# A change to a kernel

A Trainium2 kernel in Tile. Each change is traced through the code before it is run; then its result is given, and at the end why.

## The inputs

From the reference program:

~~~python
D_MODEL = 2048
BATCH = 1
SEQ = 256
DEPTH = 1
GRID_W = 64
EPS = 1e-6
ROPE_THETA = 10000.0
DA_HEADS = 4
DA_HEAD_DIM = 128
DA_WIDTH = DA_HEADS * 2 * DA_HEAD_DIM
Q_BLOCK = 128
NA_HEADS = 8
NA_HEAD_DIM = 128
NA_WIDTH = NA_HEADS * NA_HEAD_DIM
NA_KH_MAX = 8
NA_KW = 16
D_FF = 4 * D_MODEL
N_BRANCHES = 2
IN_SPLITS = [DA_WIDTH, DA_WIDTH, DA_WIDTH, NA_WIDTH, NA_WIDTH, NA_WIDTH, N_BRANCHES * D_MODEL]
IN_COLS = sum(IN_SPLITS)
kernel_name = "hybrid_diffattn_neighattn_gated_encoder"
_drawn_inputs = setup_inputs
def setup_inputs(seed: int = 0) -> dict:
    key = jax.random.key(seed)
    ks = jax.random.split(key, 20)
    f32 = jnp.float32
    def nrm(k, shape, scale):
        return jax.random.normal(k, shape, f32) * scale
    def gain(k, n):
        return 1.0 + 0.05 * jax.random.normal(k, (DEPTH, n), f32)
    return {
        "x": jax.random.normal(ks[0], (BATCH, SEQ, D_MODEL), f32),
        "w_in": nrm(ks[1], (DEPTH, D_MODEL, IN_COLS), D_MODEL ** -0.5),
        "w_branch_a": nrm(ks[2], (DEPTH, DA_WIDTH, D_MODEL), DA_WIDTH ** -0.5),
        "w_branch_b": nrm(ks[3], (DEPTH, NA_WIDTH, D_MODEL), NA_WIDTH ** -0.5),
        "w_out": nrm(ks[4], (DEPTH, D_MODEL, D_MODEL), D_MODEL ** -0.5),
        "norm_mix_pre": gain(ks[5], D_MODEL),
        "norm_mix_post": gain(ks[6], D_MODEL),
        "norm_mlp_pre": gain(ks[7], D_MODEL),
        "norm_mlp_post": gain(ks[8], D_MODEL),
        "lam_q1": nrm(ks[9], (DEPTH, DA_HEAD_DIM), 0.1),
        "lam_k1": nrm(ks[10], (DEPTH, DA_HEAD_DIM), 0.1),
        "lam_q2": nrm(ks[11], (DEPTH, DA_HEAD_DIM), 0.1),
        "lam_k2": nrm(ks[12], (DEPTH, DA_HEAD_DIM), 0.1),
        "subln_w": gain(ks[13], 2 * DA_HEAD_DIM),
        "na_rpb": nrm(ks[14], (DEPTH, NA_HEADS, 2 * NA_KH_MAX - 1, 2 * NA_KW - 1), 0.1),
        "w_up": nrm(ks[15], (DEPTH, D_MODEL, D_FF), D_MODEL ** -0.5),
        "w_down": nrm(ks[16], (DEPTH, D_FF, D_MODEL), D_FF ** -0.5),
    }
def setup_inputs(seed=0):
    import zlib
    import numpy as np
    out = dict(_drawn_inputs(seed))
    spreads = {}
    factors = {'na_rpb': 3.514}
    for name, (base, spread) in spreads.items():
        noise = np.random.default_rng([zlib.crc32(name.encode()), seed]).standard_normal(out[name].shape)
        drawn = base * np.exp(spread * noise) if base else spread * noise
        out[name] = __import__('jax').numpy.asarray(drawn.astype(out[name].dtype))
    for name, factor in factors.items():
        out[name] = (out[name] * factor).astype(out[name].dtype)
    return out
~~~

## The kernel

This version passes the check below.

~~~python
from contextlib import ExitStack, nullcontext
from functools import partial
import numpy as np
import concourse.bass as bass
import concourse.tile as tile
from concourse import mybir
from concourse.masks import make_identity
from concourse._compat import with_exitstack
F32 = mybir.dt.float32
F32R = mybir.dt.float32r
AF = mybir.ActivationFunctionType
ALU = mybir.AluOpType
AX = mybir.AxisListType
P = 128
D = 2048
T = 256
KD = D // P
DFF = 4 * D
HD = 128
EPS = 1e-6
LAMBDA_INIT = 0.8 - 0.6 * float(np.exp(-0.3 * 0))
SCALE = HD**-0.5
GRID_W = 64
NA_KW = 16
NEG = -1e30
NMM = 4
QA, KA, VA, QN, KN, VN, GA, GB = 0, 1024, 2048, 3072, 4096, 5120, 6144, 8192
TC = dict(schedule_with_timeline_sim=True)
@with_exitstack
def encoder_layer(ctx: ExitStack, tc: tile.TileContext, a, out):
    nc = tc.nc
    PSUM = bass.MemoryType.PSUM
    const = ctx.enter_context(tc.tile_pool(name="const", bufs=1))
    pages = ctx.enter_context(tc.tile_pool(name="pages", bufs=27))
    wp = ctx.enter_context(tc.tile_pool(name="wp", bufs=3))
    tmp = ctx.enter_context(tc.tile_pool(name="tmp", bufs=6))
    tiny = ctx.enter_context(tc.tile_pool(name="tiny", bufs=8))
    dram = ctx.enter_context(tc.tile_pool(name="dram", bufs=1, space=bass.MemoryType.DRAM))
    mm = ctx.enter_context(tc.tile_pool(name="mm", bufs=NMM, space=PSUM))
    ms = ctx.enter_context(tc.tile_pool(name="ms", bufs=8 - NMM, space=PSUM))
    def page(shape, dt, name):
        return pages.tile(shape, dt, tag="pg", name=name)
    def t1k(name):
        return tmp.tile([P, T], F32, tag="t1k", name=name)
    def t2k(name, dt=F32):
        return tmp.tile([P, 2, T], dt, tag="t2k", name=name, bufs=7)
    def bank(name, big=False):
        if big:
            return mm.tile([P, 512], F32, tag="mm", name=name)
        return ms.tile([P, 512], F32, tag="ms", name=name)
    def small(w, name):
        return tiny.tile([P, w], F32, tag=f"s{w}", name=name)
    def junk512(n):
        return tmp.tile([P, 2, T], F32, tag="t2k", name=n, bufs=7)
    def along_tokens(r, b, name):
        ps = bank(f"{name}_p")
        for t in range(2):
            dg = t1k(f"{name}_d{t}")
            nc.vector.tensor_scalar_mul(dg[:, :P], ident, r[:, t : t + 1])
            nc.tensor.matmul(ps[:, t * P : (t + 1) * P], ones, dg[:, :P], start=True, stop=True)
        nc.scalar.copy(b, ps[:, :T])
    def inv_rms(ss, n, name, r=None):
        w = ss.shape[1]
        ms_ = small(w, f"{name}_m")
        nc.vector.tensor_scalar(ms_, ss, 1.0 / n, EPS, op0=ALU.mult, op1=ALU.add)
        if r is None:
            r = small(w, f"{name}_r")
        nc.gpsimd.tensor_tensor(r, ms_, expo[:, :w], op=ALU.pow)
        return r
    last_load = [None]
    def load(src, k0, nk, c0, cw, name):
        raw = wp.tile([P, nk, cw], F32, tag="raw", name=f"{name}_w")
        view = src[k0 * P : (k0 + nk) * P, c0 : c0 + cw].rearrange("(k p) c -> p k c", p=P)
        last_load[0] = nc.sync.dma_start(raw, view).ins
        return raw
    def split(raw, name, pieces=2, after=(), then=None):
        _, nk, cw = raw.shape
        hi = wp.tile([P, nk, cw], F32R, tag="hi", name=f"{name}_h")
        lo = wp.tile([P, nk, cw], F32R, tag="lo", name=f"{name}_l")
        for s in range(pieces):
            part = (
                (slice(None), slice(s * nk // pieces, (s + 1) * nk // pieces))
                if nk > 1
                else (slice(None), slice(None), slice(s * cw // pieces, (s + 1) * cw // pieces))
            )
            with ExitStack() as order:
                for ins in after[s] if after else ():
                    order.enter_context(tc.issue_after(ins))
                nc.scalar.copy(hi[part], raw[part])
                nc.vector.tensor_sub(lo[part], raw[part], hi[part].bitcast(F32))
            if then:
                for k in range(s * nk // pieces, (s + 1) * nk // pieces):
                    then(k)
        return hi, lo
    def weight(src, k0, nk, c0, cw, name, after=()):
        return split(load(src, k0, nk, c0, cw, name), name, after=after)
    g_pre = const.tile([P, KD], F32, name="g_pre")
    nc.scalar.dma_start(g_pre, a["g_mix_pre"])
    ident = const.tile([P, P], F32, name="ident")
    make_identity(nc, ident)
    expo = const.tile([P, 4], F32, name="expo")
    nc.gpsimd.memset(expo, -0.5)
    ones = const.tile([P, P], F32, name="ones")
    nc.gpsimd.memset(ones, 1.0)
    xT = [page([P, 4, T], F32, f"xT{i}") for i in range(4)]
    first = [wp.tile([P, 4, 512], F32, tag="raw", name=f"first{i}_w") for i in range(3)]
    fv = [
        a["w_in"][i * 4 * P : (i + 1) * 4 * P, QA : QA + 512].rearrange("(k p) c -> p k c", p=P)
        for i in range(3)
    ]
    for k in range(4):
        nc.sync.dma_start(first[0][:, k], fv[0][:, k])
        nc.sync.dma_start(xT[0][:, k], a["xT"][:, k])
    for i in range(1, 4):
        for h in range(2):
            ks = slice(h * 2, h * 2 + 2)
            if i < 3:
                nc.sync.dma_start(first[i][:, ks], fv[i][:, ks])
            last_load[0] = nc.sync.dma_start(
                xT[i][:, ks], a["xT"][:, i * 4 + h * 2 : i * 4 + h * 2 + 2]
            ).ins
    g_mlp = const.tile([P, KD], F32, name="g_mlp")
    subln = const.tile([P, 2], F32, name="subln")
    cosT = const.tile([P, T], F32, name="cosT")
    sinT = const.tile([P, T], F32, name="sinT")
    lq = t2k("lq").rearrange("p a (b d) -> p (a b) d", d=HD)
    mask = const.tile([P, GRID_W], F32, name="mask")
    def small_inputs():
        nc.sync.dma_start(cosT, a["cosT"])
        nc.sync.dma_start(sinT, a["sinT"])
        for i, n in enumerate(("lam_q1", "lam_k1", "lam_q2", "lam_k2")):
            nc.sync.dma_start(lq[:, i], a[n].partition_broadcast(P))
        nc.sync.dma_start(subln, a["subln"])
        nc.sync.dma_start(mask, a["mask"])
        nc.sync.dma_start(g_mlp, a["g_mlp_pre"])
    pending = []
    chores = []
    pace = [1]
    def advance(n):
        if chores:
            with tc.issue_after(last_load[0]):
                chores.pop(0)()
        for _ in range(n):
            if pending:
                g = pending.pop(0)
                if next(g, None):
                    pending.append(g)
    def wgroup(src, c0, act, nk, evac, name, first=(), hook=None, mid=None, after={}, k_first=False, inner=None):
        ps = [bank(f"{name}_p{b}", True) for b in range(4)]
        def product(b, k, w):
            hi, lo = w
            cs = slice(b * P, (b + 1) * P)
            mv = act(k)
            nc.tensor.matmul(ps[b], hi[:, k % 4, cs], mv, start=(k == 0), stop=False)
            nc.tensor.matmul(
                ps[b][:, :T], lo[:, k % 4, cs], mv[:, :T], start=False, stop=(k == nk - 1)
            )
        for ch in range(nk // 4):
            ks = range(ch * 4, ch * 4 + 4)
            order = hook(ch) if hook else None
            advance(pace[0])
            if ch < len(first):
                w = split(
                    first[ch], f"{name}_{ch}", 4 if ch == 0 else 2, then=lambda k: x_part(ch * 4 + k)
                )
            else:
                w = weight(src, ch * 4, 4, c0, 512, f"{name}_{ch}", [after.get(ch, ())] * 2)
            if k_first and ch == 0:
                last = None
                for k in ks:
                    last = (inner(k) if inner else None) or last
                    with tc.issue_after(last) if last else nullcontext():
                        for b in range(4):
                            product(b, k, w)
            else:
                for b in range(4):
                    for k in ks:
                        product(b, k, w)
                    if ch == nk // 4 - 1:
                        if mid and b == 0:
                            mid()
                        evac(b, ps[b])
    def agroup(src, c0, stat, nk, evac, name, tail=1, between=None):
        ps = [bank(f"{name}_p{t}", True) for t in range(2)]
        def product(t, k, w):
            hi, lo = w
            sh, sl = stat(k, t)
            nc.tensor.matmul(ps[t], sh, hi[:, k % 4], start=(k == 0), stop=False)
            nc.tensor.matmul(ps[t], sh, lo[:, k % 4], start=False, stop=False)
            nc.tensor.matmul(ps[t], sl, hi[:, k % 4], start=False, stop=(k == nk - 1))
        n = nk // 4
        for ch in range(n - tail):
            advance(pace[0])
            w = weight(src, ch * 4, 4, c0, 512, f"{name}_{ch}")
            for t in range(2):
                for k in range(ch * 4, ch * 4 + 4):
                    product(t, k, w)
        advance(pace[0])
        ws = [weight(src, ch * 4, 4, c0, 512, f"{name}_{ch}") for ch in range(n - tail, n)]
        for t in range(2):
            last = None
            for i, k in enumerate(range((n - tail) * 4, nk)):
                if t and between:
                    last = between(i) or last
                with tc.issue_after(last) if last else nullcontext():
                    product(t, k, ws[i // 4])
            evac(t, ps[t])
    def halves(ps, name):
        r = t1k(f"{name}_r")
        nc.scalar.copy(r, ps[:, T:])
        s = t1k(f"{name}_s")
        nc.vector.tensor_add(s, ps[:, :T], r)
        return s
    hT = [page([P, 2, 512], F32R, f"hT{i}") for i in range(8)]
    def x_part(k):
        src = xT[k // 4][:, k % 4]
        d = hT[k // 2][:, k % 2]
        g = g_pre[:, k : k + 1]
        nc.scalar.activation(d[:, :T], src, AF.Copy, scale=g)
        nc.vector.scalar_tensor_tensor(
            d[:, T:], src, g, d[:, :T].bitcast(F32), op0=ALU.mult, op1=ALU.subtract
        )
    hmov = lambda k: hT[k // 2][:, k % 2]
    hstat = lambda k, t: (
        hT[k // 2][:, k % 2, t * P : (t + 1) * P],
        hT[k // 2][:, k % 2, T + t * P : T + (t + 1) * P],
    )
    rx = const.tile([P, 2], F32, name="rx")
    rxb = const.tile([P, T], F32, name="rxb")
    rxs = const.tile([P, 2], F32, name="rxs")
    lam = const.tile([P, 1], F32, name="lam")
    subs = const.tile([P, 2], F32, name="subs")
    bias = []
    NR = 7
    W = 2 * GRID_W - 1
    skew = dram.tile([8 * NR, GRID_W, W], F32, name="skew")
    ssx = const.tile([P, 8], F32, name="ssx")
    xp = []
    def x_rows(i):
        xt = page([P, 2, 512], F32, f"x_{i}")
        nc.sync.dma_start(
            xt, a["x"].rearrange("(t p) c -> p t c", p=P)[:, :, i * 512 : (i + 1) * 512]
        )
        xp.append(xt)
    def x_squares(i):
        for t in range(2):
            j = junk512("jx0").rearrange("p a b -> p (a b)")
            nc.scalar.activation(
                j, xp[i][:, t], AF.Square, accum_out=ssx[:, t * 4 + i : t * 4 + i + 1]
            )
    def row_scales():
        sx = small(2, "sx")
        nc.vector.tensor_reduce(sx, ssx.rearrange("p (t h) -> p t h", h=4), axis=AX.X, op=ALU.add)
        inv_rms(sx, D, "rx", rx)
        along_tokens(rx, rxb, "rxb")
        nc.vector.tensor_scalar_mul(rxs, rx, SCALE)
        nc.vector.tensor_mul(cosT, cosT, rxb)
        nc.vector.tensor_mul(sinT, sinT, rxb)
    def head_constants():
        lv = t2k("lv")
        lpv = lv[:, 0].rearrange("p (c d) -> p c d", c=2)
        nc.vector.tensor_mul(lpv, lq[:, 0::2], lq[:, 1::2])
        ls = small(2, "ls")
        nc.vector.tensor_reduce(ls, lpv, axis=AX.X, op=ALU.add)
        le = small(2, "le")
        nc.scalar.activation(le, ls, AF.Exp)
        nc.vector.scalar_tensor_tensor(
            lam, le[:, 0:1], LAMBDA_INIT, le[:, 1:2], op0=ALU.add, op1=ALU.subtract
        )
        nc.vector.tensor_scalar_mul(subs, subln, 1.0 - LAMBDA_INIT)
    def skew_write(h):
        nc.sync.dma_start(
            skew[h * NR : (h + 1) * NR].rearrange("r c j -> c r j"),
            a["rpbp"][h].partition_broadcast(GRID_W),
        )
    def position_bias(j):
        bt = page([P, 2, 6, GRID_W], F32, f"bias{j}")
        for hh in range(2):
            h = j * 2 + hh
            for rr in range(2):
                v = skew[h * NR : (h + 1) * NR]
                o = v.offset + (1 - rr) * GRID_W * W + GRID_W - 1
                src = bass.AP(v.tensor, o, [[W - 1, GRID_W], [GRID_W * W, 6], [1, GRID_W]])
                nc.sync.dma_start(bt[rr * 64 : (rr + 1) * 64, hh], src)
            nc.vector.tensor_add(
                bt[:, hh], bt[:, hh], mask.unsqueeze(1).to_broadcast([P, 6, GRID_W])
            )
        bias.append(bt)
    def prelude(ch):
        if ch == 2:
            with tc.issue_after(last_load[0]):
                small_inputs()
                x_rows(0)
        if ch == 3:
            with tc.issue_after(last_load[0]):
                x_rows(1)
            for k in range(12, 16):
                x_part(k)
    def second(ch):
        if ch == 0:
            with tc.issue_after(last_load[0]):
                x_rows(2)
                x_rows(3)
        if ch < 2:
            x_squares(2 * ch)
            x_squares(2 * ch + 1)
        if ch == 2:
            row_scales()
        if ch == 3:
            head_constants()
    oT = {}
    def parts(dst, at, src):
        hi, lo = dst
        nc.scalar.copy(hi[at], src)
        nc.vector.tensor_sub(lo[at], src, hi[at].bitcast(F32))
    def product3(ps, stat, s_at, mov, m_at, start, stop):
        for i, (sp, mp) in enumerate(((0, 0), (0, 1), (1, 0))):
            nc.tensor.matmul(
                ps, stat[sp][s_at], mov[mp][m_at], start=start and i == 0, stop=stop and i == 2
            )
    def rope_evac(dst):
        def evac(b, ps):
            s = halves(ps, "rope")
            u = t1k("rope_u")
            nc.vector.tensor_mul(u[0:64], s[64:128], sinT[64:128])
            nc.vector.tensor_mul(u[64:128], s[0:64], sinT[0:64])
            nc.vector.tensor_mul(s, s, cosT)
            nc.vector.tensor_add(s, s, u)
            parts(dst, (slice(None), b), s)
        return evac
    def plain_evac(dst):
        def evac(b, ps):
            parts(dst, (slice(None), b), halves(ps, "pl"))
        return evac
    def scaled_evac(dst):
        def evac(b, ps):
            s = halves(ps, "sc")
            nc.vector.tensor_mul(s, s, rxb)
            parts(dst, (slice(None), b), s)
        return evac
    def v_evac(dst):
        hi, lo = dst
        def evac(t, ps):
            r = rx[:, t : t + 1]
            nc.scalar.activation(hi[:, t], ps, AF.Copy, scale=r)
            nc.vector.scalar_tensor_tensor(
                lo[:, t], ps, r, hi[:, t].bitcast(F32), op0=ALU.mult, op1=ALU.subtract
            )
        return evac
    def p_transposed(p, name):
        pt = bank(f"{name}_pt")
        for kt in range(2):
            for t in range(2):
                nc.tensor.transpose(
                    pt[:, kt * T + t * P : kt * T + (t + 1) * P],
                    p[:, t, kt * P : (kt + 1) * P],
                    ident,
                )
        r = [t2k(f"{name}_pT{i}", F32R) for i in range(2)]
        parts(r, slice(None), pt.rearrange("p (k q) -> p k q", k=2))
        return r
    def diff_head(h, qT, kT, v, hl, sc):
        p = t2k(f"dp{h}")
        for t in range(2):
            s = bank(f"ds{h}{t}")
            for c in range(2):
                product3(
                    s[:, c * T : (c + 1) * T],
                    qT,
                    (slice(None), hl * 2 + c, slice(t * P, (t + 1) * P)),
                    kT,
                    (slice(None), hl * 2 + c),
                    True,
                    True,
                )
            nb = small(2, f"dnb{h}{t}")
            nc.vector.tensor_reduce(
                nb, s.rearrange("p (c k) -> p c k", c=2), axis=AX.X, op=ALU.max, negate=True
            )
            nbs = small(2, f"dnbs{h}{t}")
            nc.vector.tensor_scalar_mul(nbs, nb, sc[t])
            e = t2k(f"de{h}{t}")
            z = small(2, f"dz{h}{t}")
            for c in range(2):
                nc.scalar.activation(
                    e[:, c],
                    s[:, c * T : (c + 1) * T],
                    AF.Exp,
                    bias=nbs[:, c : c + 1],
                    scale=sc[t],
                    accum_out=z[:, c : c + 1],
                )
            rz = small(2, f"drz{h}{t}")
            nc.vector.reciprocal(rz, z)
            nc.vector.tensor_mul(rz[:, 1:2], rz[:, 1:2], lam)
            nc.vector.tensor_scalar_mul(e[:, 1], e[:, 1], rz[:, 1:2])
            nc.vector.scalar_tensor_tensor(
                p[:, t], e[:, 0], rz[:, 0:1], e[:, 1], op0=ALU.mult, op1=ALU.subtract
            )
        yield True
        pT = p_transposed(p, f"d{h}")
        yield True
        o = bank(f"do{h}")
        for t in range(2):
            for kt in range(2):
                product3(
                    o[:, t * T : (t + 1) * T],
                    pT,
                    (slice(None), kt, slice(t * P, (t + 1) * P)),
                    v,
                    (slice(None), kt, slice(hl * T, (hl + 1) * T)),
                    kt == 0,
                    kt == 1,
                )
        ss = small(2, f"dss{h}")
        on = t2k(f"don{h}")
        for t in range(2):
            nc.scalar.activation(
                on[:, t], o[:, t * T : (t + 1) * T], AF.Square, accum_out=ss[:, t : t + 1]
            )
        r = inv_rms(ss, 2 * HD, f"dr{h}")
        for t in range(2):
            nc.vector.tensor_scalar_mul(on[:, t], o[:, t * T : (t + 1) * T], r[:, t : t + 1])
        yield True
        pt = bank(f"dot{h}")
        for eb in range(2):
            for t in range(2):
                nc.tensor.transpose(
                    pt[:, eb * T + t * P : eb * T + (t + 1) * P],
                    on[:, t, eb * P : (eb + 1) * P],
                    ident,
                )
        ot = page([P, 2, 512], F32R, f"oaT{h}")
        for eb in range(2):
            src = pt[:, eb * T : (eb + 1) * T]
            g = subs[:, eb : eb + 1]
            nc.scalar.activation(ot[:, eb, :T], src, AF.Copy, scale=g)
            nc.vector.scalar_tensor_tensor(
                ot[:, eb, T:], src, g, ot[:, eb, :T].bitcast(F32), op0=ALU.mult, op1=ALU.subtract
            )
            oT["a", h * 2 + eb] = ot[:, eb]
    def na_head(h, qT, kT, v, hl):
        p = t2k(f"np{h}")
        s = bank(f"ns{h}")
        for t in range(2):
            product3(
                s[:, t * T : (t + 1) * T],
                qT,
                (slice(None), hl, slice(t * P, (t + 1) * P)),
                kT,
                (slice(None), hl),
                True,
                True,
            )
        b = bias[h // 2][:, h % 2]
        for t in range(2):
            nc.vector.scalar_tensor_tensor(
                p[:, t],
                s[:, t * T : (t + 1) * T],
                rxs[:, t : t + 1],
                b[:, 2 - 2 * t : 6 - 2 * t].rearrange("p i c -> p (i c)"),
                op0=ALU.mult,
                op1=ALU.add,
            )
        nb = small(2, f"nnb{h}")
        nc.vector.tensor_reduce(nb, p, axis=AX.X, op=ALU.max, negate=True)
        z = small(2, f"nz{h}")
        for t in range(2):
            nc.scalar.activation(
                p[:, t], p[:, t], AF.Exp, bias=nb[:, t : t + 1], accum_out=z[:, t : t + 1]
            )
        rz = small(2, f"nrz{h}")
        nc.vector.reciprocal(rz, z)
        for t in range(2):
            nc.vector.tensor_scalar_mul(p[:, t], p[:, t], rz[:, t : t + 1])
        yield True
        pT = p_transposed(p, f"n{h}")
        yield True
        o = bank(f"no{h}")
        for kt in range(2):
            product3(
                o[:, :T],
                v,
                (slice(None), kt, slice(hl * P, (hl + 1) * P)),
                pT,
                (slice(None), kt),
                kt == 0,
                kt == 1,
            )
        if h % 2 == 0:
            oT["nt", h // 2] = page([P, 2, 512], F32R, f"onT{h}")
        ot = oT["nt", h // 2][:, h % 2]
        nc.scalar.copy(ot[:, :T], o[:, :T])
        nc.vector.tensor_sub(ot[:, T:], o[:, :T], ot[:, :T].bitcast(F32))
        oT["n", h] = ot
    w_in = a["w_in"]
    head = dict(first=first, hook=prelude, k_first=True)
    head_k = dict(hook=second)
    for kind in ("a", "n"):
        for half in range(2):
            qc, kc, vc = (QA, KA, VA) if kind == "a" else (QN, KN, VN)
            off = half * 512
            nm = f"{kind}{half}"
            qT, kT = [[page([P, 4, T], F32R, f"{c}{nm}{i}") for i in range(2)] for c in "qk"]
            v = [page([P, 2, 512], F32R, f"v{nm}{i}") for i in range(2)]
            qev, kev = (rope_evac, rope_evac) if kind == "a" else (plain_evac, scaled_evac)
            wgroup(w_in, qc + off, hmov, KD, qev(qT), f"q{nm}", **(head if nm == "a0" else {}))
            wgroup(w_in, kc + off, hmov, KD, kev(kT), f"k{nm}", **(head_k if nm == "a0" else {}))
            agroup(w_in, vc + off, hstat, KD, v_evac(v), f"v{nm}")
            if kind == "a":
                sc = [rxs[:, t : t + 1] for t in range(2)] if half == 0 else [SCALE] * 2
                pending += [diff_head(half * 2 + hl, qT, kT, v, hl, sc) for hl in range(2)]
            else:
                pending += [na_head(half * 4 + hl, qT, kT, v, hl) for hl in range(4)]
            if nm == "a0":
                chores += [partial(skew_write, h) for h in range(8)]
            elif nm == "a1":
                chores += [partial(position_bias, j) for j in range(2)]
            elif nm == "n0":
                chores += [lambda: None] * 10 + [partial(position_bias, j) for j in range(2, 4)]
    pace[0] = 2
    mT = []
    for cg in range(4):
        gate = []
        for br, gc in (("a", GA), ("b", GB)):
            g = page([P, 4, T], F32, f"g{br}{cg}")
            def gate_evac(b, ps, g=g):
                s = halves(ps, "gate")
                nc.vector.tensor_mul(s, s, rxb)
                nc.scalar.activation(g[:, b], s, AF.Sigmoid)
            wgroup(w_in, gc + cg * 512, hmov, KD, gate_evac, f"g{br}{cg}")
            gate.append(g)
        advance(99)
        for g, br, src, o in ((gate[0], "a", a["w_branch_a"], "a"), (gate[1], "b", a["w_branch_b"], "n")):
            def br_evac(b, ps, g=g):
                s = halves(ps, "br")
                nc.vector.tensor_mul(g[:, b], g[:, b], s)
            wgroup(src, cg * 512, lambda k, o=o: oT[o, k], 8, br_evac, f"b{br}{cg}")
        mh = page([P, 4, T], F32R, f"mh{cg}")
        ml = page([P, 4, T], F32R, f"ml{cg}")
        nc.vector.tensor_add(gate[0], gate[0], gate[1])
        nc.scalar.copy(mh, gate[0])
        nc.vector.tensor_sub(ml, gate[0], mh.bitcast(F32))
        mT.append((mh, ml))
    def mstat(k, t):
        mh, ml = mT[k // 4]
        return mh[:, k % 4, t * P : (t + 1) * P], ml[:, k % 4, t * P : (t + 1) * P]
    gpost = [page([P, 1024], F32, f"gpost{h}") for h in range(2)]
    for h in range(2):
        nc.sync.dma_start(
            gpost[h], a["g_mix_post"][:, h * 1024 : (h + 1) * 1024].partition_broadcast(P)
        )
    x2 = [page([P, 1024], F32, f"x2_{i}") for i in range(4)]
    for t in range(2):
        for h in range(2):
            nc.sync.dma_start(
                x2[t * 2 + h], a["x"][t * P : (t + 1) * P, h * 1024 : (h + 1) * 1024]
            )
    yw = [page([P, 1024], F32, f"yw{i}") for i in range(4)]
    ssy = [small(4, f"ssy{t}") for t in range(2)]
    ss2 = [small(4, f"ss2{t}") for t in range(2)]
    ry = const.tile([P, 2], F32, name="ry")
    r2 = const.tile([P, 2], F32, name="r2")
    r2b = const.tile([P, T], F32, name="r2b")
    hT2 = [page([P, 2, 512], F32R, f"h2T{i}") for i in range(8)]
    def post_norm(t):
        sy = small(1, f"sy{t}")
        nc.vector.tensor_reduce(sy, ssy[t], axis=AX.X, op=ALU.add)
        inv_rms(sy, D, f"ry{t}", ry[:, t : t + 1])
    def residual_parts(t, c, after=None):
        cs = slice((c % 2) * 512, (c % 2 + 1) * 512)
        xt = x2[t * 2 + c // 2][:, cs]
        with tc.issue_after(after) if after else nullcontext():
            nc.vector.scalar_tensor_tensor(
                xt, yw[t * 2 + c // 2][:, cs], ry[:, t : t + 1], xt, op0=ALU.mult, op1=ALU.add
            )
        for h in range(2):
            pt = bank(f"h2T_t{t}{c}{h}")
            for i in range(2):
                kk = h * 2 + i
                last = nc.tensor.transpose(
                    pt[:, i * P : (i + 1) * P], xt[:, kk * P : (kk + 1) * P], ident
                )
            for i in range(2):
                k = c * 4 + h * 2 + i
                d = hT2[k // 2][:, k % 2]
                src = pt[:, i * P : (i + 1) * P]
                hi = d[:, t * P : (t + 1) * P]
                g = g_mlp[:, k : k + 1]
                act = nc.scalar.activation(hi, src, AF.Copy, scale=g)
                vec = nc.vector.scalar_tensor_tensor(
                    d[:, T + t * P : T + (t + 1) * P],
                    src,
                    g,
                    hi.bitcast(F32),
                    op0=ALU.mult,
                    op1=ALU.subtract,
                )
        return last.ins, act.ins, vec.ins
    def between(i):
        return residual_parts(0, i - 5)[0] if i in (5, 6) else None
    def mlp_squares(t):
        for c in range(4):
            cs = slice((c % 2) * 512, (c % 2 + 1) * 512)
            j = junk512("jx").rearrange("p a b -> p (a b)")
            nc.scalar.activation(
                j, x2[t * 2 + c // 2][:, cs], AF.Square, accum_out=ss2[t][:, c : c + 1]
            )
    def mlp_scale(t):
        s2 = small(1, f"s2{t}")
        nc.vector.tensor_reduce(s2, ss2[t], axis=AX.X, op=ALU.add)
        inv_rms(s2, D, f"r2{t}", r2[:, t : t + 1])
    for cg in range(4):
        def y_evac(t, ps, cg=cg):
            j = junk512("jy").rearrange("p a b -> p (a b)")
            nc.scalar.activation(j, ps, AF.Square, accum_out=ssy[t][:, cg : cg + 1])
            cs = slice((cg % 2) * 512, (cg % 2 + 1) * 512)
            nc.vector.tensor_mul(yw[t * 2 + cg // 2][:, cs], ps, gpost[cg // 2][:, cs])
            if cg == 3:
                post_norm(t)
        agroup(
            a["w_out"], cg * 512, mstat, KD, y_evac, f"y{cg}", *((2, between) if cg == 3 else ())
        )
    mlp_squares(0)
    tail = [residual_parts(1, 0)]
    after = {1: tail[0][1:]}
    def first_up_inner(k):
        if k == 1:
            tail.append(residual_parts(1, 1, tail[0][2]))
            after[2] = tail[-1][1:]
            return tail[-1][0]
    def first_up_chunk(ch):
        if 1 <= ch <= 2:
            residual_parts(0, ch + 1)
            tail.append(residual_parts(1, ch + 1, tail[-1][2]))
        if ch == 2:
            with tc.issue_after(tail[-1][1]):
                mlp_squares(1)
            for t in range(2):
                mlp_scale(t)
    first_up = dict(
        after=after,
        hook=first_up_chunk,
        inner=first_up_inner,
        mid=partial(along_tokens, r2, r2b, "r2b"),
        k_first=True,
    )
    ust = {}
    def usplit(i):
        uh = page([P, 4, T], F32R, f"uh{i}")
        ul = page([P, 4, T], F32R, f"ul{i}")
        nc.scalar.copy(uh, uT[i])
        nc.vector.tensor_sub(ul, uT[i], uh.bitcast(F32))
        ust[i] = (uh, ul)
    def dweight(k):
        if k % 4 == 0 and k // 4 not in ust:
            usplit(k // 4)
        return weight(a["w_down"], k, 1, 0, D, f"d{k}")
    uT = []
    for cg in range(DFF // 512):
        u = page([P, 4, T], F32, f"u{cg}")
        def u_evac(b, ps, u=u):
            s = halves(ps, "up")
            nc.vector.scalar_tensor_tensor(s, s, 0.0, r2b, op0=ALU.max, op1=ALU.mult)
            nc.scalar.activation(u[:, b], s, AF.Square)
        wgroup(a["w_up"], cg * 512, lambda k: hT2[k // 2][:, k % 2], KD, u_evac, f"u{cg}", **({} if cg else first_up))
        uT.append(u)
        if cg == DFF // 512 - 2:
            usplit(0)
    acc = [[bank(f"acc{t}{c}", t * 4 + c >= 8 - NMM) for c in range(4)] for t in range(2)]
    NK = DFF // P
    LAST = 3
    def dmm(k, t, c, w):
        uh, ul = ust[k // 4]
        ts_ = slice(t * P, (t + 1) * P)
        cs = slice(c * 512, (c + 1) * 512)
        hi, lo = w
        nc.tensor.matmul(acc[t][c], uh[:, k % 4, ts_], hi[:, 0, cs], start=(k == 0), stop=False)
        nc.tensor.matmul(acc[t][c], uh[:, k % 4, ts_], lo[:, 0, cs], start=False, stop=False)
        nc.tensor.matmul(
            acc[t][c], ul[:, k % 4, ts_], hi[:, 0, cs], start=False, stop=(k == NK - 1)
        )
    ws = [dweight(k) for k in range(2)]
    for t in range(2):
        for k in range(2):
            for c in range(4):
                dmm(k, t, c, ws[k])
    for k in range(2, NK - LAST):
        w = dweight(k)
        for t in range(2):
            for c in range(4):
                dmm(k, t, c, w)
    gp2 = [page([P, 1024], F32, f"gp2{h}") for h in range(2)]
    for h in range(2):
        nc.sync.dma_start(
            gp2[h], a["g_mlp_post"][:, h * 1024 : (h + 1) * 1024].partition_broadcast(P)
        )
    ws = [dweight(k) for k in range(NK - LAST, NK)]
    for t in range(2):
        ssd = small(4, f"ssd{t}")
        zw = [page([P, 1024], F32, f"zw{t}{h}") for h in range(2)]
        for c in range(4):
            for i in range(LAST):
                dmm(NK - LAST + i, t, c, ws[i])
            j = junk512("jd").rearrange("p a b -> p (a b)")
            nc.scalar.activation(j, acc[t][c], AF.Square, accum_out=ssd[:, c : c + 1])
            cs = slice((c % 2) * 512, (c % 2 + 1) * 512)
            nc.vector.tensor_mul(zw[c // 2][:, cs], acc[t][c], gp2[c // 2][:, cs])
        sd = small(1, f"sd{t}")
        nc.vector.tensor_reduce(sd, ssd, axis=AX.X, op=ALU.add)
        rd = inv_rms(sd, D, f"rd{t}")
        for c in range(4):
            cs = slice((c % 2) * 512, (c % 2 + 1) * 512)
            z = zw[c // 2][:, cs]
            nc.vector.scalar_tensor_tensor(
                z, z, rd, x2[t * 2 + c // 2][:, cs], op0=ALU.mult, op1=ALU.add
            )
            nc.sync.dma_start(out[t * P : (t + 1) * P, c * 512 : (c + 1) * 512], z)
def _host_arrays(inputs):
    f = {k: np.ascontiguousarray(v) for k, v in inputs.items()}
    arr = {
        "x": f["x"][0],
        "xT": f["x"][0].T.reshape(KD, P, T).transpose(1, 0, 2),
        "w_in": f["w_in"][0],
        "w_branch_a": f["w_branch_a"][0],
        "w_branch_b": f["w_branch_b"][0],
        "w_out": f["w_out"][0],
        "w_up": f["w_up"][0],
        "w_down": f["w_down"][0],
        "g_mix_pre": f["norm_mix_pre"][0].reshape(KD, P).T,
        "g_mlp_pre": f["norm_mlp_pre"][0].reshape(KD, P).T,
        "g_mix_post": f["norm_mix_post"],
        "g_mlp_post": f["norm_mlp_post"],
        "subln": f["subln_w"][0].reshape(2, P).T,
        "lam_q1": f["lam_q1"],
        "lam_k1": f["lam_k1"],
        "lam_q2": f["lam_q2"],
        "lam_k2": f["lam_k2"],
        "rpbp": np.pad(f["na_rpb"][0][:, 4:11], ((0, 0), (0, 0), (48, 48))),
    }
    inv = np.float32(1.0) / (
        np.float32(10000.0) ** (np.arange(0, HD, 2, dtype=np.float32) / np.float32(HD))
    )
    ang = np.arange(T, dtype=np.float32)[:, None] * inv[None, :].astype(np.float32)
    cos, sin = np.cos(ang).T, np.sin(ang).T
    arr["cosT"] = np.concatenate([cos, cos]).astype(np.float32)
    arr["sinT"] = np.concatenate([sin, -sin]).astype(np.float32)
    col = np.arange(GRID_W)
    start = np.clip(col - NA_KW // 2, 0, GRID_W - NA_KW)[:, None]
    m = np.where((col >= start) & (col < start + NA_KW), 0.0, NEG).astype(np.float32)
    arr["mask"] = np.concatenate([m, m])
    return {k: np.ascontiguousarray(v) for k, v in arr.items()}
def kernel(**inputs):
    import concourse.bacc as _bacc
    from concourse.bass_utils import run_bass_kernel_spmd as _run
    arrays = {f"in_{k}": v for k, v in _host_arrays(inputs).items()}
    nc = _bacc.Bacc("TRN2", target_bir_lowering=False, num_devices=1)
    aps = {
        k[3:]: nc.dram_tensor(k, v.shape, mybir.dt.from_np(v.dtype), kind="ExternalInput").ap()
        for k, v in arrays.items()
    }
    o = nc.dram_tensor("out_y", (T, D), F32, kind="ExternalOutput").ap()
    with tile.TileContext(nc, **TC) as tc:
        encoder_layer(tc, aps, o)
    r = _run(nc, [arrays], core_ids=[0])
    return r.results[0]["out_y"].reshape(1, T, D)
~~~

## The check

Each version is built for the chip and then run in the instruction-level simulator with its race detector on. The run must end, and the outputs must be finite and agree with the reference within bounds. A version can fail by a data race, a semaphore race, a deadlock, NaN or inf, wrong values, a read of memory that it has not written, or a refusal by the build. The simulator fills memory that was never written with NaN and refuses most reads of bytes that still belong to an earlier tile. Tile gives a tile its slot at its first write; tiles of one tag take their slots in the order in which the code first writes them, while other ready work may be reordered; a deadlock over slots is found when the kernel is built.

## Change 1, to the kernel above

~~~diff
--- before.py
+++ after.py
@@ -77,6 +77,7 @@
         _, nk, cw = raw.shape
         hi = wp.tile([P, nk, cw], F32R, tag="hi", name=f"{name}_h")
         lo = wp.tile([P, nk, cw], F32R, tag="lo", name=f"{name}_l")
+        prev = ()
         for s in range(pieces):
             part = (
                 (slice(None), slice(s * nk // pieces, (s + 1) * nk // pieces))
@@ -84,13 +85,13 @@
                 else (slice(None), slice(None), slice(s * cw // pieces, (s + 1) * cw // pieces))
             )
             with ExitStack() as order:
-                for ins in after[s] if after else ():
+                for ins in (*(after[s] if after else ()), *prev):
                     order.enter_context(tc.issue_after(ins))
                 nc.scalar.copy(hi[part], raw[part])
                 nc.vector.tensor_sub(lo[part], raw[part], hi[part].bitcast(F32))
-            if then:
-                for k in range(s * nk // pieces, (s + 1) * nk // pieces):
-                    then(k)
+                if then:
+                    for k in range(s * nk // pieces, (s + 1) * nk // pieces):
+                        prev = then(k)
         return hi, lo
     def weight(src, k0, nk, c0, cw, name, after=()):
         return split(load(src, k0, nk, c0, cw, name), name, after=after)
@@ -216,10 +217,11 @@
         src = xT[k // 4][:, k % 4]
         d = hT[k // 2][:, k % 2]
         g = g_pre[:, k : k + 1]
-        nc.scalar.activation(d[:, :T], src, AF.Copy, scale=g)
-        nc.vector.scalar_tensor_tensor(
+        i = nc.scalar.activation(d[:, :T], src, AF.Copy, scale=g).ins
+        j = nc.vector.scalar_tensor_tensor(
             d[:, T:], src, g, d[:, :T].bitcast(F32), op0=ALU.mult, op1=ALU.subtract
-        )
+        ).ins
+        return i, j
     hmov = lambda k: hT[k // 2][:, k % 2]
     hstat = lambda k, t: (
         hT[k // 2][:, k % 2, t * P : (t + 1) * P],
@@ -287,26 +289,21 @@
             )
         bias.append(bt)
     def prelude(ch):
-        if ch == 2:
-            with tc.issue_after(last_load[0]):
-                small_inputs()
-                x_rows(0)
         if ch == 3:
-            with tc.issue_after(last_load[0]):
-                x_rows(1)
             for k in range(12, 16):
                 x_part(k)
     def second(ch):
-        if ch == 0:
-            with tc.issue_after(last_load[0]):
-                x_rows(2)
-                x_rows(3)
-        if ch < 2:
-            x_squares(2 * ch)
-            x_squares(2 * ch + 1)
-        if ch == 2:
+        with tc.issue_after(last_load[0]):
+            if ch == 0:
+                small_inputs()
+            if ch < 2:
+                x_rows(2 * ch)
+                x_rows(2 * ch + 1)
+        if ch in (1, 2):
+            x_squares(2 * ch - 2)
+            x_squares(2 * ch - 1)
+        if ch == 3:
             row_scales()
-        if ch == 3:
             head_constants()
     oT = {}
     def parts(dst, at, src):
~~~

### Trace

**Step 1. The diff, hunk by hunk.**
- `split`, first part: adds `prev = ()`, a Python tuple. No memory is touched.
- `split`, second part: the `issue_after` list becomes `after[s]` plus `prev`. The `then(k)` calls move inside the `ExitStack`, and their result is kept in `prev`. This affects order on ScalarE and VectorE for writes to `hi`, `lo` (pool `wp`) and `hT`.
- `x_part`: returns its two instructions, the activation and the `scalar_tensor_tensor`. Operands are unchanged.
- `prelude`: no longer calls `small_inputs`, `x_rows(0)` or `x_rows(1)`. Only `x_part(12..15)` at chunk 3 remains.
- `second`: `small_inputs()` at chunk 0, `x_rows(0..1)` at chunk 0, `x_rows(2..3)` at chunk 1, squares at chunks 1 and 2, `row_scales` and `head_constants` at chunk 3. Tiles concerned include `cosT`, `sinT`, `lq`, `subln`, `mask`, `g_mlp`, the `x_` pages (tag `pg`), `ssx`, `rx`, `rxb`, `rxs`.

**Step 2. Can the new order edges in `split` form a cycle?**
For `qa0` chunk 0, `pieces` is 4 and `nk` is 4, so piece s covers k = s. At s = 0, `prev` is empty: copy, sub, then `x_part(0)`, giving `prev = (i0, j0)`. At s = 1 the copy on ScalarE gets an edge to i0, and the sub on VectorE gets an edge to j0. `x_part(1)` also sits inside that block and gets the same edges. At s = 3 the edges point to i2 and j2.

For chunk 1, `pieces` is 2. Piece 0 handles k = 4 and 5, and `prev` keeps only the pair of k = 5, which piece 1 follows. Every edge points to an instruction traced earlier, and every data dependency does too: copy before sub, activation before `scalar_tensor_tensor`. A cycle would need one edge pointing forward, and there is none.

In later `split` calls `then` is None, so `prev` stays `()` and `(*after[s], *prev)` equals the old list. `after[s]` is a tuple of instructions such as `tail[0][1:]`, or `()`, and both unpack.

**Step 3. Are the values from `x_part` usable?**
`.ins` is taken on the results of `nc.scalar.activation` and `nc.vector.scalar_tensor_tensor`. `residual_parts` takes `.ins` on the same two builders and passes them to `issue_after`. `prelude` ignores the returned pair at chunk 3. Nothing is wrong here.

**Step 4. `x_part` for k = 12..15.**
`xT[3]` is loaded at the top in the `range(1, 4)` loop, before any group. `hT[6]` and `hT[7]` are written in `prelude(3)` before the products of chunk 3 read them through `hmov`. The order holds.

**Step 5. When is `small_inputs` now traced, and who reads its tiles before that?**
The main loop starts with kind "a", half 0, `nm = "a0"`. The first call is `wgroup(w_in, QA, hmov, KD, qev(qT), "qa0", **head)`, with `qev = rope_evac` and `hook = prelude`. Only after this returns is `wgroup(..., "ka0", **head_k)` called, with `hook = second`.

Trips of the first call, with `nk // 4 = 4`:
- ch = 0: `prelude(0)` does nothing, then the split of `first[0]`, then products with `k_first`.
- ch = 1: `prelude(1)` does nothing, then products for b = 0..3.
- ch = 2: `prelude(2)` now does nothing. Before the change it issued the loads of `cosT` and `sinT`.
- ch = 3: `prelude(3)` runs the four `x_part` calls. For each b the products finish, then `if ch == nk // 4 - 1:` leads to `evac(b, ps[b])`.

That `evac` is the body of `rope_evac`. For b = 0 it runs:
`nc.vector.tensor_mul(u[0:64], s[64:128], sinT[64:128])`,
`nc.vector.tensor_mul(u[64:128], s[0:64], sinT[0:64])`,
`nc.vector.tensor_mul(s, s, cosT)`.
The same happens for b = 1, 2 and 3. All twelve reads are traced inside the `qa0` call.

**Step 6. Is there any earlier writer of `cosT` or `sinT`?**
`cosT = const.tile([P, T], F32, name="cosT")` only names the tile. The printed writers are `nc.sync.dma_start(cosT, a["cosT"])` in `small_inputs`, its twin for `sinT`, and the in-place multiplies in `row_scales`. The only caller of `small_inputs` is now `second` with `if ch == 0:`, in the `ka0` call, after all four evacuations of `qa0`. `row_scales` comes later still, at chunk 3.

Could the scheduler issue the load ahead of the reads? Dependencies follow the traced order. A write traced after a read is a write-after-read, so the DMA must wait for the twelve reads. `issue_after(last_load[0])` adds only an edge behind a load. No edge makes the multiply wait for the DMA, so on every schedule the multiply sees `cosT` and `sinT` before any write.

Since a tile gets its slot at its first write, these reads even name a tile without a slot. Whether that is stopped while building or when the read runs is not shown by printed lines. In both cases the fault is a read of unwritten memory, and the simulator's fill would be NaN.

**Step 7. The other tiles moved with `small_inputs`.**
- `lq`: read in `head_constants` at chunk 3 of `ka0`, after chunk 0. Fine.
- `subln`: same place. Fine.
- `mask`: read in `position_bias`, a chore queued after `a1`. Fine.
- `g_mlp`: read in `residual_parts`, much later. Fine.

**Step 8. The moved row loads and squares.**
Chunk 0 appends `xp[0]` and `xp[1]`, and chunk 1 appends `xp[2]` and `xp[3]`. At chunk 1 `x_squares(0)` and `x_squares(1)` read the first two; at chunk 2 `x_squares(2)` and `x_squares(3)` read the rest. All eight columns of `ssx` are filled before `row_scales` reduces them at chunk 3.

`row_scales` is traced in the hook, before the `ka0` evacuations, so k would still take the scaled `cosT`. `rx` is ready before `v_evac`. These are consistent.

**Step 9. Slots of tag `pg`.**
At this point 4 `xT`, 8 `hT`, 4 for q and k, 4 `x_` and 2 for v make 22, below 27. The pages of `qT` are now first written before `x_0`, which changes only slot order.

**Step 10. Weighing.**
The ordering edges, `x_rows`, the squares and the slots close. The first group's rope evacuation reads `cosT` and `sinT` with their only loads traced one group later, which is certain on every schedule. The forecast is a read of never-written memory at the first rope evacuation of `qa0`. NaN further on would be only its consequence.

Verdict before the run: it reads memory that it has not written, or goes out of bounds (chance of passing: 2 in 100).

### Result

The version read memory that it had not written, or went out of bounds.

~~~text
RuntimeError: Attempt to read data for sbuf tensor sinT_117 (id: 20) accessed memory that's uninitialized
~~~

## Trying a fix

Steps 5 and 6 found this fault. The message's `sinT_117` is the `sinT` of the first multiply in `rope_evac`, and its sbuf tensor is the unwritten tile. The `qa0` call must trace the loads of `sinT` and `cosT`; the other small inputs can stay in `second`.

~~~diff
--- before.py
+++ after.py
@@ -128,6 +128,4 @@
     mask = const.tile([P, GRID_W], F32, name="mask")
     def small_inputs():
-        nc.sync.dma_start(cosT, a["cosT"])
-        nc.sync.dma_start(sinT, a["sinT"])
         for i, n in enumerate(("lam_q1", "lam_k1", "lam_q2", "lam_k2")):
             nc.sync.dma_start(lq[:, i], a[n].partition_broadcast(P))
@@ -291,4 +289,7 @@
     def prelude(ch):
         if ch == 3:
+            with tc.issue_after(last_load[0]):
+                nc.sync.dma_start(cosT, a["cosT"])
+                nc.sync.dma_start(sinT, a["sinT"])
             for k in range(12, 16):
                 x_part(k)
~~~

Both loads are traced in `prelude(3)`, before any evacuation of `qa0`, so every rope multiply waits for them. `row_scales` still multiplies the tables after those reads and before the reads of `ka0`. Both tiles sit in `const`, so no slot of a shared tag is added. The remaining risk is a hidden fault in the moved row loads, or in `lq`, whose first write comes later among the 7 `t2k` slots; the order of its uses closes, so a pass is likely. Chance of passing: 93 in 100.

The patched version passed the check.

The run confirms that loading `cosT` and `sinT` in `prelude(3)` cures the fault; the patched version was not run on a chip. The patch gives up one part of the change: these two loads return to the first group. The other small inputs and the row loads stay in `second`. The cause's "The `qa0` call must trace the loads" is too narrow: any place traced before that group's first evacuation would do.

## Why change 1 failed

The rule comes from the code and the message: dependencies follow traced order, so a read traced before a tile's only load is not held for that load. Before the change, `prelude` called `small_inputs()` at chunk 2 of the q group, ahead of that group's evacuations, and this protected the reads.

A chip would be harmed: the loads still come after the reads, so the first q heads would be rotated with whatever SBUF held. That is not run.

The trace in hindsight. The forecast was right. Steps 5 and 6 hold and decided it. The recount agrees: three table reads for each of four b values make twelve, and the pages in step 9, 4 + 8 + 4 + 4 + 2, make 22. Step 6 left open whether the build or the read would stop the version; the message shows an attempted read of an sbuf tensor that has an id, so the fault likely showed at the read and not as a refusal by the build. Step 6's "the DMA must wait for the twelve reads" lumps two loads together: the load of `sinT` waits for its eight reads and the load of `cosT` for its four. Its remark about a tile without a slot decided nothing. The check found no second fault in the patched version.

To carry over. When loads move from one group's hook to another's, list every reader of each moved tile, the evacuations of the earlier group included, and check that each is traced after the load.
